# Decoder layer with multi-window attention, gated mixing and convolutional gated feed-forward

A Trainium2 kernel in Tile, and a series of changes to it. Each change is traced through the code, then its result is given.

The kernel handles 1056 tokens as three chunks of 352 columns, first normalising tokens in row tiles and transposing them into the feature-major pairs `hT`. Weight units stream through `raw` (two slots) and are split by ScalarE and another engine into high and low parts, so that each product is three TensorE matmuls per term into one of eight `bank` slots. Attention and sample work is interleaved through `beat`; the branches are then gated, mixed, projected and normalised again into `h2`, and a feed-forward loop over 32 units accumulates into `acc`. Most large tiles share tag `T` with 17 slots. Tile orders the engines from each tile's reads and writes, and a new tile waits until a slot of its tag is released.

## The inputs

The reference program's inputs, by name, type and shape:

~~~text
x_prompt: float32 [1, 1024, 1024]
x_sample: float32 [8, 4, 1024]
cache_a_kv: float32 [1, 8, 128, 2, 2, 64]
cache_b1_kv: float32 [1, 8, 128, 2, 4, 64]
cache_b2_kv: float32 [1, 8, 512, 2, 4, 64]
cache_b3_kv: float32 [1, 8, 2048, 2, 4, 64]
state_conv: float32 [1, 8, 2, 4096]
w_in: float32 [1, 1024, 5120]
sinks_a: float32 [1, 8]
w_branch_a: float32 [1, 512, 1024]
w_branch_b: float32 [1, 256, 1024]
w_out: float32 [1, 1024, 1024]
norm_mix_pre: float32 [1, 1024]
norm_mix_post: float32 [1, 1024]
norm_ffn_pre: float32 [1, 1024]
norm_ffn_post: float32 [1, 1024]
w_up: float32 [1, 1024, 8192]
conv_w: float32 [1, 3, 4096]
conv_b: float32 [1, 4096]
w_down: float32 [1, 4096, 1024]
~~~

## The kernel

This version passes the check below. Parts that the changes do not touch are left out, as marked.

~~~python
from collections import deque
from contextlib import ExitStack
import numpy as np
import concourse.bass as bass
import concourse.tile as tile
from concourse import mybir
from concourse._compat import with_exitstack
F32 = mybir.dt.float32
F32R = mybir.dt.float32r
AF = mybir.ActivationFunctionType
OP = mybir.AluOpType
AX = mybir.AxisListType
PSUM = bass.MemoryType.PSUM
D = 1024
SEQ = 1024
NS = 32
T = SEQ + NS
CH = 352
NCH = 3
KT = D // 128
FT = 32
BIG = 1e30
EPS = 1e-6
GROUPS = ((128, 1), (512, 4), (2048, 16))
def natural(t, g, pos):
    if g < 2:
        return t[:, pos:pos + 128]
    if g == 2:
        r, i = divmod(pos, 256)
        return t[:, 0:SEQ].rearrange("p (i r) -> p r i", r=4)[:, r, i:i + 128]
    s = pos // 64
    return t[:, 0:SEQ].rearrange("p (j s) -> p s j", s=16)[:, s:s + 2, :]
def split(t, g, pos):
    return t.rearrange("p (s j) -> p s j", s=2) if g == 3 else t
@with_exitstack
def trunk(ctx, tc, a):
    nc = tc.nc
    pe, act, dve, pool, sp = nc.tensor, nc.scalar, nc.vector, nc.gpsimd, nc.sync
    ctx.enter_context(tc.manual_schedule())
    const = ctx.enter_context(tc.tile_pool(name="const", bufs=1))
    wpool = ctx.enter_context(tc.tile_pool(name="wpool", bufs=1))
    cpool = ctx.enter_context(tc.tile_pool(name="cpool", bufs=1))
    tpool = ctx.enter_context(tc.tile_pool(name="tpool", bufs=1))
    spool = ctx.enter_context(tc.tile_pool(name="spool", bufs=1))
    psum = ctx.enter_context(tc.tile_pool(name="psum", bufs=8, space=PSUM))
    dram = ctx.enter_context(tc.tile_pool(name="dram", bufs=1, space=bass.MemoryType.DRAM))
    def T_(name, dt=F32, n=T):
        return tpool.tile([128, n], dt, name=name, tag="T", bufs=17, padded_shape=[128, 1074])
    def bank(name="bank", dt=F32):
        return psum.tile([128, 512], dt, name=name, tag="bank")
    def C_(name):
        return cpool.tile([128, KT, CH], F32R, name=name, tag="C", bufs=6)
    ident = const.tile([128, 128], F32, name="ident")
    gfp = const.tile([128, KT], F32, name="gfp")
    small = {}
    def tiny(name, n=1, bufs=4):
        return spool.tile([128, n], F32, name=name, tag=f"tiny_{name}", bufs=bufs, padded_shape=[128, max(n, 3)])
    def as32(ap):
        return ap.bitcast(F32)
    def w_load(src, n=1024):
        raw = wpool.tile([128, n], F32, name="raw", tag="raw", bufs=2, padded_shape=[128, 1024])
        sp.dma_start(raw, src)
        return raw
    def w_split(raw, tiles=None, eng=None):
        n = raw.shape[1]
        if tiles is None:
            h = wpool.tile([128, n], F32R, name="wh", tag="W", bufs=6, padded_shape=[128, 1024])
            l = wpool.tile([128, n], F32R, name="wl", tag="W", bufs=6, padded_shape=[128, 1024])
        else:
            h, l = tiles
        act.copy(h, raw)
        (eng or pool).tensor_tensor(l, raw, as32(h), op=OP.subtract)
        return h, l
    class Stream:
        def __init__(self, units, eng):
            self.units, self.eng = units, eng
            self.raw, self.hl = {}, {}
        def load(self, i):
            if i < len(self.units) and i not in self.raw:
                src, n, mk = self.units[i]
                self.raw[i] = w_load(src, n)
        def cut(self, i, eng=None, ahead=True):
            if i < len(self.units) and i not in self.hl:
                self.load(i)
                mk = self.units[i][2]
                self.hl[i] = w_split(self.raw[i], mk() if mk else None, eng or self.eng)
                if ahead:
                    self.load(i + 1)
                    self.load(i + 2)
        def get(self, i):
            self.cut(i)
            return self.hl[i]
    def rstd_of(ssq, rows):
        n = ssq.shape[1]
        v, s, r, t = (tiny(x, n, 2) for x in "vsrt")
        p = slice(rows[0], rows[1])
        dve.tensor_scalar(v[p], ssq[p], 1.0 / D, EPS, op0=OP.mult, op1=OP.add)
        act.activation(s[p], v[p], AF.Sqrt)
        dve.reciprocal(r[p], s[p])
        dve.tensor_tensor(t[p], r[p], r[p], op=OP.mult)
        dve.tensor_tensor(t[p], t[p], v[p], op=OP.mult)
        dve.tensor_scalar(t[p], t[p], -0.5, 1.5, op0=OP.mult, op1=OP.add)
        dve.tensor_tensor(r[p], r[p], t[p], op=OP.mult)
        return r
    def row(name):
        g = T_("row_" + name, n=D)
        src = a[name]
        sp.dma_start(g, bass.AP(tensor=src.tensor, offset=src.offset, ap=[[0, 128], [1, D]]))
        return g
    def to_features(xn, rows, hh, hl, c0):
        r0, r1 = rows
        n = r1 - r0
        for half in range(2):
            p = bank("tr")
            pv = p.rearrange("p (k t) -> p k t", k=4)
            for k in range(4):
                kk = 4 * half + k
                pe.transpose(pv[:, k, :n], xn[r0:r1, kk * 128:(kk + 1) * 128], ident[r0:r1, r0:r1])
            oh = hh[:, 4 * half:4 * half + 4, c0:c0 + n]
            ol = hl[:, 4 * half:4 * half + 4, c0:c0 + n]
            act.copy(oh, pv[:, :, :n])
            dve.tensor_tensor(ol, pv[:, :, :n], as32(oh), op=OP.subtract)
    hT = [(C_("hh"), C_("hl")) for _ in range(NCH)]
    xs = {}
    def load_x(c):
        for i in range(3):
            n = 96 if i == 2 else 128
            t0 = c * CH + i * 128
            x = xs[c, i] = T_("x", n=D)
            sp.dma_start(x[:n], a["x"][t0:t0 + n])
    ssqs = {}
    def first_square(c, i):
        n = 96 if i == 2 else 128
        if i == 0:
            ssqs[c] = tiny("ssq", 3, 2)
            dve.memset(ssqs[c], 1.0)
        scr = T_("scr", n=D)
        act.activation(scr[:n], xs[c, i][:n], AF.Square, accum_out=ssqs[c][:n, i:i + 1])
        if i == 2:
            ssqs[c] = rstd_of(ssqs[c], (0, 128))
    def first_scale(c, i, gain):
        n = 96 if i == 2 else 128
        x = xs[c, i]
        dve.scalar_tensor_tensor(x[:n], x[:n], ssqs[c][:n, i:i + 1], gain[:n], op0=OP.mult, op1=OP.mult)
    def first_turn(c, i):
        n = 96 if i == 2 else 128
        to_features(xs.pop((c, i)), (0, n), *hT[c], i * 128)
    def product(ps, terms, mid=None, late=False):
        mm = []
        for wh, wl, xh, xl in terms:
            mm += [(wh, xh), (wl, xh), (wh, xl)]
        if late:
            mm = mm[0::3] + mm[1::3] + mm[2::3]
        for i, (w, x) in enumerate(mm):
            if mid is not None and i == len(mm) // 2:
                mid()
            pe.matmul(ps, lhsT=w, rhs=x, start=(i == 0), stop=(i == len(mm) - 1))
    def unit_terms(hl, xh, xl, nk=KT, k0=0):
        h, l = (t.rearrange("p (k c) -> p k c", c=128) for t in hl)
        return [(h[:, k0 + k], l[:, k0 + k], xh[:, k], xl[:, k]) for k in range(nk)]
    p1 = ExitStack()
    w1 = p1.enter_context(tc.tile_pool(name="w1", bufs=1))
    cfgs = [("a", 0, 0)] + [("b", g, hp) for g in (3, 2, 1) for hp in range(2)]
    order = []
    for kind, g, hp in cfgs:
        if kind == "a":
            order += [(5, "v", kind, g, hp), (4, "k", kind, g, hp)] + [(j, "q", kind, 0, j) for j in range(4)]
        else:
            o = (g - 1) * 2 + hp
            order += [(18 + o, "v", kind, g, hp), (12 + o, "k", kind, g, hp), (6 + o, "q", kind, g, hp)]
    units = [(a["w_in"][ct], 1024, None) for ct, *_ in order]
    tab_order = [(kind, g, hp) for _, what, kind, g, hp in order if what == "q"]
    ab_of = {}
    seq2 = []
    def add2(kind, j):
        seq2.append((kind, j))
        units.append((a["w_in"][24 + j] if kind == "ga" else a["w_in"][32 + j], 1024, None)
                     if kind != "y" else (a["w_ab"][j], 768, None))
    for j in (0, 1):
        add2("ga", j)
        add2("gb", j)
    for x in (("y", 0), ("ga", 2), ("y", 1), ("gb", 2), ("ga", 3), ("gb", 3)):
        add2(*x)
    for j in range(2, KT):
        add2("y", j)
        if j + 3 < KT:
            add2("ga", j + 2)
            add2("gb", j + 2)
# ... lines 189 to 191 left out
    nsink = const.tile([128, 8], F32, name="nsink")
    psink = const.tile([128, 8], F32, name="psink")
    sink_s = const.tile([128, 4], F32, name="sink_s")
    sk = a["sinks"]
    def load_sinks():
        sp.dma_start(psink, bass.AP(tensor=sk.tensor, offset=sk.offset, ap=[[0, 128], [1, 8]]))
        for i in range(2):
            for h in range(4):
                sp.dma_start(sink_s[32 * h:32 * h + 32, i:i + 1],
                             bass.AP(tensor=sk.tensor, offset=sk.offset + 4 * i + h, ap=[[0, 32], [1, 1]]))
        dve.tensor_scalar(nsink, psink, -1.0, None, op0=OP.mult)
        dve.tensor_scalar(sink_s[:, 2:4], sink_s[:, 0:2], -1.0, None, op0=OP.mult)
    qkv_s = dram.tile([48, NS, 64], F32, name="qkv_s")
    o_a = [None] * 4
    run = [None, None]
    def perm_cols(dst, g, c):
        n = CH if c < 2 else CH - NS
        t0 = c * CH
        if g < 2:
            return dst[:, t0:t0 + n], (lambda s: s[:, 0:n])
        d = 4 if g == 2 else 16
        v = dst[:, 0:SEQ].rearrange("p (r i) -> p r i", r=d)[:, :, t0 // d:(t0 + n) // d]
        return v, (lambda s: s[:, 0:n].rearrange("p (i r) -> p r i", r=d))
    flip = [0]
    def evac(dst, src, scale=None, eng=None):
        flip[0] = (flip[0] + 1) % 3
        if eng == "act" or (eng is None and flip[0]):
            act.activation(dst, src, AF.Copy, scale=1.0 if scale is None else scale)
        elif scale is None:
            dve.tensor_copy(dst, src)
        else:
            dve.tensor_scalar(dst, src, scale, None, op0=OP.mult)
    def store_prompt(t, g, hp, kv):
        if g == 0:
            sp.dma_start(a["p_a"][kv], t[:, 896:1024])
        elif g == 1:
            sp.dma_start(a["p_1"][hp, kv], t[:, 896:1024])
        elif g == 2:
            sp.dma_start(a["p_2"][hp, kv].rearrange("p (r i) -> p r i", r=4),
                           t[:, 0:SEQ].rearrange("p (r i) -> p r i", r=4)[:, :, 128:256])
        else:
            sp.dma_start(a["p_3"][hp, kv], t[:, 0:SEQ])
    def store_sample(ct, kind, what, g, hp, st):
        p = bank("trs")
        pe.transpose(p[:NS, :128], st, ident)
        r = w1.tile([NS, 128], F32, name="srow", tag="srow", bufs=1)
        act.copy(r, p[:NS, :128])
        act.dma_start(qkv_s[2 * ct:2 * ct + 2].rearrange("h t d -> t h d"), r.rearrange("t (h d) -> t h d", h=2))
        if what != "q":
            o = a[("s_a", "s_1", "s_2", "s_3")[g]]
            win = o.shape[1]
            kv = 0 if what == "k" else 1
            act.dma_start(o[:, win - 4:win, kv, hp * 128:(hp + 1) * 128], r)
    def v_tokens(vT):
        vt = T_("vtok", n=SEQ)
        for half in range(2):
            p = bank("trv")
            for i in range(4):
                o = (4 * half + i) * 128
                pe.transpose(p[:, i * 128:(i + 1) * 128], vT[:, o:o + 128], ident)
            evac(vt[:, half * 512:(half + 1) * 512], p)
        return vt
# ... lines 254 to 256 left out
    def slot(g, i):
        return (i % 2) * 4 + i // 2 if g == 2 else i
    def stat_ap(t, g, s=0):
        if g == 3:
            return bass.AP(tensor=t.tensor, offset=t.offset + 4 * s, ap=[[64, 64], [8, 8], [1, 4]])
        ap = [[16, 128], [2048, 2], [1, 16]] if g == 2 else [[4, 128], [512, 8], [1, 4]]
        return bass.AP(tensor=t.tensor, offset=t.offset, ap=ap)
    def store_stat(g, hp, t):
        d = stats[g, hp] = dram.tile([SEQ, 4], F32, name=f"stat{g}{hp}")
        if g == 3:
            for s in range(2):
                sp.dma_start(stat_ap(d, 3, s), t[64 * s:64 * s + 64])
        else:
            sp.dma_start(stat_ap(d, 2), t.rearrange("p (e r) x -> p e (r x)", e=2))
    def load_stat(g, hp):
        if g == 3:
            return
        d = stats[g + 1, hp]
        t = past[hp] = w1.tile([128, 8, 4], F32, name="past", tag="past", bufs=2)
        sp.dma_start(t.rearrange("p (e r) x -> p e (r x)", e=2) if g == 2 else t, stat_ap(d, g))
    def attention(n, kind, g, hp, q, k, vt):
# ... lines 278 to 297 left out
        if kind == "b":
            had = past.pop(hp, None)
            if g > 1:
                out = w1.tile([128, 8, 4], F32, name="stat", tag="stat", bufs=2)
        def scores(i):
            s = st[i] = dict(kb=blocks[i])
            nk = 128 * len(blocks[i])
            S = [bank("S") for _ in range(2)]
# ... lines 306 to 311 left out
            P = s["P"] = w1.tile([128, 2, nk], F32, name="P", tag="P", bufs=3, padded_shape=[128, 2, 256])
# ... lines 313 to 334 left out
        def scale(i):
# ... lines 336 to 344 left out
            if old is not None:
# ... lines 346 to 354 left out
                wb = s["wb"] = w1.tile([128, 2, 64], F32, name="wb", tag="wb", bufs=2)
# ... lines 356 to 358 left out
        def turn(i):
            s = st[i]
            m = len(s["kb"])
            PT = bank("PT")
            for h in range(2):
                for j in range(m):
                    o = (h * m + j) * 128
                    pe.transpose(PT[:, o:o + 128], s["P"][:, h, j * 128:(j + 1) * 128], ident)
            yield 0.22 * m
            n = 256 * m
            PTs = s["PTs"] = w1.tile([128, n], F32, name="PTs", tag="PTs", bufs=2, padded_shape=[128, 512])
            act.copy(PTs, PT[:, :n])
        def values(i):
            s = st[i]
            m = len(s["kb"])
            O = s["O"] = bank("O")
# ... lines 375 to 397 left out
    flying = []
    waiting = deque()
    RANK = (2, 0, 1, 3)
    def attention_step():
        cost = 0.0
        if not waiting and nexts:
            waiting.extend(attention(*nexts.popleft()))
        if waiting:
            i, stages = waiting.popleft()
            flying.append([i, stages, 0])
        parts = []
# ... lines 409 to 421 left out
    def load_tab(n):
        if n < len(tab_order) and n not in tabs:
            kind, g, hp = tab_order[n]
            tabs[n] = tab = w1.tile([128, 2, 256], F32, name="tab", tag="tab", bufs=2)
            w = 128 if g == 3 else 256
            ti = hp if kind == "a" else 4 + (g - 1) * 2 + hp
            sp.dma_start(tab[:, :, :w], a["tab_p"][ti, :, :, :w])
    SO = {}
    def sample_group(si, cts, g):
        KC = 8
        qs = w1.tile([128, 64], F32, name="qs", tag="qs", bufs=2)
        kn = w1.tile([128, 2, 4, 64], F32, name="kn", tag="kn", bufs=1)
        base, d0 = qkv_s.tensor, qkv_s.offset
        HS = NS * 64
# ... lines 436 to 445 left out
        tab = w1.tile([128, 132], F32, name="stab", tag="stab", bufs=1)
        sp.dma_start(tab, a["tab_s"][si])
        S = w1.tile([128, 132], F32, name="sS", tag="sS", bufs=1)
        NC = 128 // KC
        tiles = {}
        def load(x, i):
            t = w1.tile([128, KC, 64], F32, name="kv", tag="kv", bufs=6)
            sp.dma_start(t, a["kv_s"][si, x, :, i * KC:(i + 1) * KC])
            tiles[x, i] = t
# ... lines 455 to 482 left out
        o = const.tile([128, 64], F32, name=f"so{si}", tag=f"so{si}")
# ... lines 484 to 487 left out
        def gather(t):
            part = w1.tile([128, 64], F32, name="part", tag="part", bufs=2)
            dve.tensor_reduce(part, t.rearrange("p k d -> p d k"), axis=AX.X, op=OP.add)
            dve.tensor_tensor(o, o, part, op=OP.add)
# ... lines 492 to 503 left out
    sa = const.tile([128, 2, 64], F32, name="sa")
    sb = const.tile([128, 2, 64], F32, name="sb")
    def cut_tile(src, name, n=T):
        h, l = T_(name + "h", F32R), T_(name + "l", F32R)
        act.copy(h[:, 0:n], src[:, 0:n])
        dve.tensor_tensor(l[:, 0:n], src[:, 0:n], as32(h[:, 0:n]), op=OP.subtract)
        return h, l
# ... lines 511 to 526 left out
    def sample_b():
# ... lines 528 to 556 left out
        for hp in range(2):
            for x in range(2):
                r, cs = slice(64 * x, 64 * x + 64), slice(32 * (2 * hp + x), 32 * (2 * hp + x) + 32)
                h, l = OB[hp]
                dve.tensor_tensor(l[r, SEQ:T], p[r, cs], as32(h[r, SEQ:T]), op=OP.subtract)
        yield 0.0
    copies = []
# ... lines 564 to 569 left out
    copies.append((a["s_a"][:, 0:124], a["cache_a"][:, 4:128]))
    copies = deque(copies)
    def copy_rows():
        if copies:
            o, s = copies.popleft()
            sp.dma_start(o, s)
    aux2 = deque()
    ends = deque()
    due = []
    OA, OB = [], []
    credit = [0.0, 0.0]
    def beat(us, ratio=1.0, ratio2=1.4):
        credit[0] = min(credit[0] + us * ratio, us)
        if credit[0] > 0 and (flying or waiting or nexts):
            credit[0] -= attention_step()
        elif ends and not (flying or waiting or nexts):
            ends.popleft()()
        credit[1] = min(credit[1] + us * ratio2, 2 * us)
        while aux2 and credit[1] > 0:
            try:
                credit[1] -= next(aux2[0])
            except StopIteration:
                aux2.popleft()
    warm = tiny("warm", 1, 1)
    dve.memset(warm, 1.0)
    act.activation(warm, warm, AF.Sqrt)
    load_x(0)
    g0 = row("g_mix_pre")
    sp.dma_start(ident, a["ident"])
    ws.load(0)
    ws.load(1)
    load_x(1)
    for i in range(3):
        first_square(0, i)
    pool.tensor_tensor(xs[0, 1], xs[0, 1], g0, op=OP.mult)
    ws.cut(0, pool)
    first_scale(0, 0, g0)
    first_scale(0, 2, g0)
    act.activation(xs[0, 1], xs[0, 1], AF.Copy, scale=ssqs[0][:, 1:2])
    first_turn(0, 0)
    first_turn(0, 1)
    first_turn(0, 2)
    ws.cut(1, pool)
    for i in range(3):
        first_square(1, i)
    load_x(2)
    load_tab(0)
    norms = deque()
    for x in range(12):
        norms.append([])
        c, y = divmod(x, 6)
        if y < 2:
            norms[-1] += [lambda c=c, i=i: first_scale(c + 1, i, g0) for i in ((0, 1), (2,))[y]]
        elif y < 5:
            norms[-1].append(lambda c=c, y=y: first_turn(c + 1, y - 2))
        if 3 <= x < 6:
            norms[-1].append(lambda x=x: first_square(2, x - 3))
    norms[-1].append(load_sinks)
    kvq = {}
    DT = 12 * 0.1495
    def finish_unit(ct, what, kind, g, hp, dst, stt):
# ... lines 631 to 638 left out
        else:
            nexts.append((hp if kind == "a" else 10 - 2 * g + hp, kind, g, hp, dst, kvq["k"], kvq["v"]))
            if kind == "a" and hp == 3:
                for i in range(2):
                    aux2.append(sample_group(i, ((i, 2), (8 + i, 0), (10 + i, 0)), 0))
                aux2.append(sample_a())
            elif kind == "b" and hp == 1:
                o = 4 * (g - 1)
                aux2.append(sample_group(1 + g, ((12 + o, 1), (24 + o, 1), (36 + o, 1)), g))
                if g == 1:
                    aux2.append(sample_b())
    later = deque()
    def next_norm():
        for step in norms.popleft() if norms else ():
            step()
    sched = [(u, c) for c in range(NCH) for u in range(3)]
    sched += [(u, c) for u in range(3, len(order)) for c in range(NCH)]
    live = {}
    for n, (u, c) in enumerate(sched):
        ct, what, kind, g, hp = order[u]
        hl = ws.get(u)
        if c == 0:
            live[u] = (T_(what + "T", n=SEQ), w1.tile([128, NS], F32, name="stt", tag="stt", bufs=3))
        dst, stt = live[u]
        ps = bank("dense")
        pc = ps[:, 0:CH]
        product(pc, unit_terms(hl, *hT[c]), (lambda: beat(DT)) if n > 5 else next_norm, n < 6 and u == 0)
        d, sh = perm_cols(dst, g, c)
        sc = -0.125 if what == "q" else None
        evac(d, sh(pc), sc)
        if c == 2:
            evac(stt, pc[:, CH - NS:CH], sc)
        if n < 6:
            next_norm()
        if n == 0:
            ws.cut(2, pool)
        if n == 7 or (n >= 9 and c == 0):
            ws.cut(3 if n == 7 else u + 1)
            if u >= 3:
                ws.cut(u + 2)
        while later:
            later.popleft()()
        beat(DT)
        if n % 6 == 5:
            copy_rows()
        if c == 2:
            later.append(lambda z=(ct, what, kind, g, hp, dst, stt): finish_unit(*z))
    u0 = len(order)
    sig = {}
    mixed = None
    mpool = None
    def end_branch(hp):
        OB.append(cut_tile(run[hp], "ob", SEQ))
        run[hp] = None
    ends += [lambda: end_branch(0), lambda: end_branch(1)]
    raw_sig = deque()
    def end_sig():
        k = raw_sig.popleft()
        act.activation(sig[k], sig[k], AF.Sigmoid)
    wo = {}
    def wo_next():
        if len(wo) < KT:
            k = (len(wo) + 3) % KT
            tl = (T_("woh", F32R, D), T_("wol", F32R, D)) if k > 2 else None
            wo[k] = w_split(w_load(a["w_out"][k]), tl, dve)
    def token_tile(i):
        c, s = divmod(i, 3)
        return c * CH + (0, 128, 224)[s], (32 if s == 2 else 0)
    def cut_mixed(i):
        t0, _ = token_tile(i)
        h, l = T_("mh", F32R, D), T_("ml", F32R, D)
        h, l = (t.rearrange("p (k t) -> p k t", k=KT) for t in (h, l))
        src = mixed[:, :, t0:t0 + 128]
        act.copy(h, src)
        pool.tensor_tensor(l, src, as32(h), op=OP.subtract)
        return h, l
    visits = [(n, range(NCH)) for n in range(len(seq2))]
    i = seq2.index(("y", 0))
    assert seq2[i:i + 3] == [("y", 0), ("ga", 2), ("y", 1)]
    visits[i:i + 3] = [(i, (0, 1)), (i + 1, range(NCH)), (i + 2, (0, 1)), (i, (2,)), (i + 2, (2,))]
    fed = u0 + 1
    for n, cols in visits:
        kind, j = seq2[n]
        hl = ws.get(u0 + n)
        while later:
            later.popleft()()
        if kind == "y" and j < 2:
            while flying or waiting or nexts or ends or (2 in cols and aux2):
                beat(1.0)
            while raw_sig:
                end_sig()
            if j:
                due.append(True)
            if j == 0 and 2 in cols:
                p1.close()
                mpool = ctx.enter_context(tc.tile_pool(name="mpool", bufs=1))
                mixed = mpool.tile([128, KT, T], F32, name="mixed", tag="M")
        if kind != "y":
            sig[kind, j] = T_("sig")
        for c in cols:
            cs = slice(c * CH, (c + 1) * CH)
            if kind != "y":
                ps = bank("dense")[:, 0:CH]
                product(ps, unit_terms(hl, *hT[c]), lambda: beat(DT, ratio2=1.75))
                if c == 0:
                    raw = bool(flying or waiting or nexts)
                act.activation(sig[kind, j][:, cs], ps, AF.Copy if raw else AF.Sigmoid)
                if raw and c == 2:
                    raw_sig.append((kind, j))
                beat(DT, ratio2=1.75)
                if raw_sig and not (flying or waiting or nexts):
                    end_sig()
                if (kind, j, c) == ("ga", 2, 1):
                    due.append(True)
            else:
                h, l = (t.rearrange("p (k c) -> p k c", c=128) for t in hl)
                pa = bank("dense")[:, 0:CH]
                product(pa, [(h[:, k], l[:, k], OA[k][0][:, cs], OA[k][1][:, cs]) for k in range(4)])
                beat(DT, ratio2=1.75)
                pb = bank("dense")[:, 0:CH]
                product(pb, [(h[:, 4 + k], l[:, 4 + k], OB[k][0][:, cs], OB[k][1][:, cs]) for k in range(2)])
                beat(DT / 2, ratio2=1.75)
                if j == KT - 1:
                    m = mixed[:, j, cs]
                    if c == 0:
                        y7 = T_("y7")
                    act.copy(m, pa)
                    act.copy(y7[:, cs], pb)
                else:
                    sga, sgb = sig["ga", j][:, cs], sig["gb", j][:, cs]
                    dve.tensor_tensor(sga, pa, sga, op=OP.mult)
                    dve.tensor_tensor(sgb, pb, sgb, op=OP.mult)
                    if mixed is not None:
                        cs = slice(0 if len(cols) == 1 else c * CH, (c + 1) * CH)
                        pool.tensor_tensor(mixed[:, j, cs], sig["ga", j][:, cs], sig["gb", j][:, cs], op=OP.add)
            if kind == "gb" and j == KT - 1:
                m = mixed[:, j, cs]
                dve.tensor_tensor(m, m, sig["ga", j][:, cs], op=OP.mult)
                dve.tensor_tensor(y7[:, cs], y7[:, cs], sig["gb", j][:, cs], op=OP.mult)
                dve.tensor_tensor(m, m, y7[:, cs], op=OP.add)
            if c == cols[0] and (kind, j) != ("ga", 2) and (j, cols) != (0, (2,)):
                fed += 1
                ws.cut(fed)
            if (n, c) == (len(seq2) - 1, 1):
                mhl = cut_mixed(0)
            if n >= len(seq2) - 2:
                wo_next()
                if c == 1:
                    wo_next()
        if n % 2:
            copy_rows()
    x2d = dram.tile([T, D], F32, name="x2d")
    while len(wo) < KT:
        wo_next()
    gpost = row("g_mix_post")
    gpre = row("g_ffn_pre")
    h2 = []
    def post(i, ps, x):
        t0, r0 = token_tile(i)
        c, s = divmod(i, 3)
        p = slice(r0, 128)
        sq = tiny("sq", 6, 2)
        junk = bank("junk")
        for half in range(2):
            act.activation(junk, ps[half], AF.Square, accum_out=sq[:, half:half + 1])
        ssq = tiny("ssq", 1, 2)
        dve.tensor_tensor(ssq, sq[:, 0:1], sq[:, 1:2], op=OP.add)
        r = rstd_of(ssq, (0, 128))
        for half in range(2):
            hs = slice(512 * half, 512 * half + 512)
            dve.scalar_tensor_tensor(ps[half], ps[half], r, gpost[:, hs], op0=OP.mult, op1=OP.mult)
        for half in range(2):
            hs = slice(512 * half, 512 * half + 512)
            dve.tensor_tensor(x[:, hs], x[:, hs], ps[half], op=OP.add)
        (act if i == 8 else sp).dma_start(x2d[t0 + r0:t0 + 128], x[p])
        sq2 = tiny("sq", 6, 2)
        for half in range(2):
            act.activation(junk, x[:, 512 * half:512 * half + 512], AF.Square, accum_out=sq2[:, half:half + 1])
        ssq2 = tiny("ssq", 1, 2)
        dve.tensor_tensor(ssq2, sq2[:, 0:1], sq2[:, 1:2], op=OP.add)
        r2 = rstd_of(ssq2, (0, 128))
        dve.scalar_tensor_tensor(x, x, r2, gpre, op0=OP.mult, op1=OP.mult)
        yield
        if s == 0:
            h2.append((C_("h2h"), C_("h2l")))
        hh, hl = h2[c]
        c0 = s * 128
        n = 128 - r0
        qs = []
        for half in range(2):
            q = bank("tr3")
            qs.append(q.rearrange("p (k t) -> p k t", k=4))
            for k in range(4):
                kk = 4 * half + k
                pe.transpose(qs[half][:, k], x[:, kk * 128:(kk + 1) * 128], ident)
        for half in range(2):
            ks = slice(4 * half, 4 * half + 4)
            act.copy(hh[:, ks, c0:c0 + n], qs[half][:, :, r0:])
        for half in range(2):
            ks = slice(4 * half, 4 * half + 4)
            dve.tensor_tensor(hl[:, ks, c0:c0 + n], qs[half][:, :, r0:], as32(hh[:, ks, c0:c0 + n]), op=OP.subtract)
        yield
    up_units = []
    for f in range(FT):
        up_units.append((a["w_up"][f], 1024, None))
        up_units.append((a["w_up"][FT + f], 1024, None))
        up_units.append((a["w_down"][f], 1024, lambda: (T_("wdh", F32R, D), T_("wdl", F32R, D))))
    us = Stream(up_units, pool)
    pend = deque()
    def load3(i):
        t0, _ = token_tile(i)
        x = T_("x3", n=D) if i % 3 == 2 else wpool.tile([128, D], F32, name="x3", tag="raw", bufs=2)
        sp.dma_start(x, a["x"][t0:t0 + 128])
        return x
    for i in range(9):
        t0, r0 = token_tile(i)
        x = x8 if i == 8 else load3(i)
        mh, ml = mhl
        if i + 1 < 9:
            mhl = cut_mixed(i + 1)
        ps = [bank("dense") for _ in range(2)]
        for n in range(KT):
            k = (n + 3) % KT if i == 0 else n
            h, l = wo[k]
            mm = [(mh, h, 0), (mh, h, 1), (mh, l, 0), (mh, l, 1), (ml, h, 0), (ml, h, 1)]
            for m, (s, w, half) in enumerate(mm):
                pe.matmul(ps[half], lhsT=s[:, k], rhs=w[:, 512 * half:512 * half + 512],
                          start=(n == 0 and m < 2), stop=(n == KT - 1 and m >= 4))
            if (i, n) == (8, 7):
                us.cut(1, None, False)
            if n == 4:
                if i == 8:
                    us.cut(0, None, False)
                    us.load(1)
                if len(pend) > 1:
                    next(pend.popleft())
        if i == 7:
            x8 = load3(8)
            us.raw[0] = T_("raw", n=D)
            sp.dma_start(us.raw[0], us.units[0][0])
        pend.append(post(i, ps, x))
        next(pend[-1])
        if i < 7:
            copy_rows()
    us.load(2)
    cws = T_("cws", n=FT * 20)
    cw = cws[:, 0:FT * 4].rearrange("p (f x) -> p f x", x=4)
    sp.dma_start(cw, a["conv"])
    stc = cws[:, FT * 4:FT * 20].rearrange("p (f x) -> p f x", x=16)
    sp.dma_start(stc, a["state"])
    sp.dma_start(gfp, a["g_ffn_post"])
    ncv = T_("ncv", n=FT * 18).rearrange("p (f x) -> p f x", x=18)
    acc = mpool.tile([128, KT, T], F32, name="acc", tag="M")
    uhl = {}
    def down(f, ct, c):
        cs = slice(c * CH, (c + 1) * CH)
        uh, ul = uhl[f]
        wh, wl = us.hl[3 * f + 2]
        ws_ = slice(ct * 128, (ct + 1) * 128)
        ps = bank("dense")[:, 0:CH]
        product(ps, [(wh[:, ws_], wl[:, ws_], uh[:, cs], ul[:, cs])])
        if f == 0:
            act.copy(acc[:, ct, cs], ps)
        else:
            dve.tensor_tensor(acc[:, ct, cs], ps, acc[:, ct, cs], op=OP.add)
    def gate(cv, us_, c, ps):
        n = CH if c < 2 else CH - NS
        dve.tensor_tensor(us_[:, c * CH:c * CH + n], ps[:, :n], cv[:, c * CH:c * CH + n], op=OP.mult)
        if c == 2:
            gs = cv[:, 1026:1072]
            gs = bass.AP(tensor=gs.tensor, offset=gs.offset, ap=[list(gs.ap[0]), [6, 8], [1, 4]])
            dve.tensor_tensor(us_[:, SEQ:T].rearrange("p (b s) -> p b s", s=4),
                              ps[:, n:].rearrange("p (b s) -> p b s", s=4), gs, op=OP.mult)
    todo = deque()
    for f in range(FT):
        at, cv = T_("a", n=1074), T_("cv", n=1072)
        us_ = T_("u")
        fr = at[:, 1026:1074].rearrange("p (b s) -> p b s", s=6)
        pool.memset(at[:, 0:2], 0.0)
        pool.tensor_copy(fr[:, :, 0:2], stc[:, f].rearrange("p (b s) -> p b s", s=2))
        held, ready = deque(), False
        turns = [(p, c) for p in range(2) for c in range(NCH)]
        if f == 0:
            turns[2:4] = turns[3], turns[2]
        for part, c in turns:
            hl = us.get(3 * f + part)
            cs = slice(c * CH, (c + 1) * CH)
            n = CH if c < 2 else CH - NS
            if pend and (f, part, c) in ((0, 0, 1), (0, 0, 2)):
                next(pend.popleft())
            ps = bank("dense")[:, 0:CH]
            product(ps, unit_terms(hl, *h2[c]))
            ready = ready or (part, c) == (0, 2)
            if part == 0:
                act.copy(at[:, 2 + c * CH:2 + c * CH + n], ps[:, :n])
                if c == 2:
                    act.copy(fr[:, :, 2:6], ps[:, n:].rearrange("p (b s) -> p b s", s=4))
                    w = [cw[:, f, x:x + 1] for x in range(4)]
                    dve.tensor_scalar(cv, at[:, 0:1072], w[0], w[3], op0=OP.mult, op1=OP.add)
                    dve.scalar_tensor_tensor(cv, at[:, 1:1073], w[1], cv, op0=OP.mult, op1=OP.add)
                    dve.scalar_tensor_tensor(cv, at[:, 2:1074], w[2], cv, op0=OP.mult, op1=OP.add)
                    act.activation(cv, cv, AF.Gelu_apprx_tanh)
                    pool.tensor_copy(ncv[:, f, 0:2], at[:, 1024:1026])
                    pool.tensor_copy(ncv[:, f, 2:18].rearrange("p (b s) -> p b s", s=2), fr[:, :, 4:6])
            else:
                held.append((c, ps))
            while held and ready:
                gate(cv, us_, *held.popleft())
            for _ in range(4):
                if todo:
                    down(*todo.popleft())
            nxt = {(0, 0): 1, (0, 1): 2, (1, 0): 3}.get((part, c))
            if nxt:
                us.cut(3 * f + nxt)
        uh, ul = T_("uh", F32R), T_("ul", F32R)
        act.copy(uh, us_)
        dve.tensor_tensor(ul, us_, as32(uh), op=OP.subtract)
        uhl[f] = (uh, ul)
        if f < FT - 2:
            todo += [(f, ct, c) for ct in range(KT) for c in range(NCH)]
        if f % 2:
            copy_rows()
        if f == FT - 2:
            sp.dma_start(a["ncv"][:, :f], ncv[:, :f])
    sp.dma_start(a["ncv"][:, FT - 2:], ncv[:, FT - 2:])
    while copies:
        copy_rows()
    ones = tiny("ones", 1, 1)
    dve.memset(ones, 1.0)
    xs4 = {}
    def load4(i):
        t0, r0 = token_tile(i)
        xs4[i] = T_("x4", n=D)
        sp.dma_start(xs4[i], x2d[t0:t0 + 128])
    def final(c, sqs):
        ss = bank("ss")
        for s in range(3):
            t0 = (0, 128, 224)[s]
            for n, sq in enumerate(sqs):
                pe.matmul(ss[:, s:s + 1], lhsT=sq[:, t0:t0 + 128], rhs=ones, start=(n == 0), stop=(n == len(sqs) - 1))
        r = rstd_of(ss[:, 0:3], (0, 128))
        yield
        for s in range(3):
            t0, r0 = token_tile(3 * c + s)
            x = xs4.pop(3 * c + s)
            for half in range(2):
                p = bank("fin")
                for k in range(4):
                    pe.transpose(p[:, k * 128:(k + 1) * 128], acc[:, 4 * half + k, t0:t0 + 128], ident)
                hs = slice(512 * half, 512 * half + 512)
                dve.scalar_tensor_tensor(x[:, hs], p, r[:, s:s + 1], x[:, hs], op0=OP.mult, op1=OP.add)
            sp.dma_start(a["y"][t0 + r0:t0 + 128], x[r0:])
            yield
    for i in range(3):
        load4(i)
    step = iter(())
    for c in range(NCH):
        cs = slice(c * CH, (c + 1) * CH)
        sqs = []
        for ct in range(KT):
# ... lines 999 to 1004 left out
            sq = wpool.tile([128, CH], F32, name="sq", tag="W", bufs=6, padded_shape=[128, 1024])
# ... lines 1006 to 1028 left out
    def put(valid, d, slope):
        return np.where(valid, slope * d.astype(np.float32), big).astype(np.float32)
# ... lines 1031 to 1062 left out
def _layout(inp):
# ... lines 1064 to 1070 left out
    w = np.concatenate([w[:, cols], w[:, 512:]], axis=1)
    def units(m):
        kt = m.shape[0] // 128
        return cc(m.reshape(kt, 128, -1, 128).transpose(2, 1, 0, 3)).reshape(-1, 128, kt * 128)
# ... lines 1075 to 1104 left out
_OUTS = {
# ... lines 1106 to 1109 left out
def build(nc, d):
    a = {}
    for n, v in d.items():
        a[n] = nc.dram_tensor(f"in_{n}", v.shape, mybir.dt.from_np(v.dtype), kind="ExternalInput").ap()
    for n, s in _OUTS.items():
        a[n] = nc.dram_tensor(f"out_{n}", s, F32, kind="ExternalOutput").ap()
    with tile.TileContext(nc) as tc:
        trunk(tc, a)
# ... lines 1118 to 1137 left out
def kernel(**inputs):
    import concourse.bacc as _bacc
    from concourse.bass_utils import run_bass_kernel_spmd as _run
    d = _layout(inputs)
    nc = _bacc.Bacc("TRN2", target_bir_lowering=False, num_devices=1)
    build(nc, d)
    r = _run(nc, [{f"in_{n}": v for n, v in d.items()}], core_ids=[0])
    return _returned({n: r.results[0][f"out_{n}"] for n in _OUTS})
~~~

## The check

Each version is built for the chip and then run in the instruction-level simulator with its race detector on. The run must end, and the outputs must be finite and agree with the reference within bounds. A version can fail by a data race (a PSUM bank conflict among them), a semaphore race, a deadlock, NaN or inf, wrong values, a read of memory that it has not written, or a refusal by the build. The simulator fills memory that was never written with NaN and refuses most reads of bytes that still belong to an earlier tile. Tile gives a tile its slot at its first write; tiles of one tag take their slots in the order in which the code first writes them, while other ready work may be reordered; a deadlock over slots is found when the kernel is built.

## Change 1, to the kernel above

~~~diff
--- before.py
+++ after.py
@@ -613,7 +613,6 @@
     for i in range(3):
         first_square(1, i)
     load_x(2)
-    load_tab(0)
     norms = deque()
     for x in range(12):
         norms.append([])
@@ -864,8 +863,6 @@
             for m, (s, w, half) in enumerate(mm):
                 pe.matmul(ps[half], lhsT=s[:, k], rhs=w[:, 512 * half:512 * half + 512],
                           start=(n == 0 and m < 2), stop=(n == KT - 1 and m >= 4))
-            if (i, n) == (8, 7):
-                us.cut(1, None, False)
             if n == 4:
                 if i == 8:
                     us.cut(0, None, False)
@@ -901,14 +898,6 @@
             act.copy(acc[:, ct, cs], ps)
         else:
             dve.tensor_tensor(acc[:, ct, cs], ps, acc[:, ct, cs], op=OP.add)
-    def gate(cv, us_, c, ps):
-        n = CH if c < 2 else CH - NS
-        dve.tensor_tensor(us_[:, c * CH:c * CH + n], ps[:, :n], cv[:, c * CH:c * CH + n], op=OP.mult)
-        if c == 2:
-            gs = cv[:, 1026:1072]
-            gs = bass.AP(tensor=gs.tensor, offset=gs.offset, ap=[list(gs.ap[0]), [6, 8], [1, 4]])
-            dve.tensor_tensor(us_[:, SEQ:T].rearrange("p (b s) -> p b s", s=4),
-                              ps[:, n:].rearrange("p (b s) -> p b s", s=4), gs, op=OP.mult)
     todo = deque()
     for f in range(FT):
         at, cv = T_("a", n=1074), T_("cv", n=1072)
@@ -916,7 +905,6 @@
         fr = at[:, 1026:1074].rearrange("p (b s) -> p b s", s=6)
         pool.memset(at[:, 0:2], 0.0)
         pool.tensor_copy(fr[:, :, 0:2], stc[:, f].rearrange("p (b s) -> p b s", s=2))
-        held, ready = deque(), False
         turns = [(p, c) for p in range(2) for c in range(NCH)]
         if f == 0:
             turns[2:4] = turns[3], turns[2]
@@ -928,7 +916,6 @@
                 next(pend.popleft())
             ps = bank("dense")[:, 0:CH]
             product(ps, unit_terms(hl, *h2[c]))
-            ready = ready or (part, c) == (0, 2)
             if part == 0:
                 act.copy(at[:, 2 + c * CH:2 + c * CH + n], ps[:, :n])
                 if c == 2:
@@ -941,9 +928,12 @@
                     pool.tensor_copy(ncv[:, f, 0:2], at[:, 1024:1026])
                     pool.tensor_copy(ncv[:, f, 2:18].rearrange("p (b s) -> p b s", s=2), fr[:, :, 4:6])
             else:
-                held.append((c, ps))
-            while held and ready:
-                gate(cv, us_, *held.popleft())
+                dve.tensor_tensor(us_[:, c * CH:c * CH + n], ps[:, :n], cv[:, c * CH:c * CH + n], op=OP.mult)
+                if c == 2:
+                    gs = cv[:, 1026:1072]
+                    gs = bass.AP(tensor=gs.tensor, offset=gs.offset, ap=[list(gs.ap[0]), [6, 8], [1, 4]])
+                    dve.tensor_tensor(us_[:, SEQ:T].rearrange("p (b s) -> p b s", s=4),
+                                      ps[:, n:].rearrange("p (b s) -> p b s", s=4), gs, op=OP.mult)
             for _ in range(4):
                 if todo:
                     down(*todo.popleft())
~~~

The change drops the early `load_tab(0)` and `us.cut(1, None, False)`, and replaces the `held`/`gate` deferral with multiplications issued straight after each `part` 1 product. Two things are to be checked: whether `cv` is fully written before every multiplication that reads it, in the order `turns` has at `f == 0`, and whether `us.hl[1]` is ready, with `raw` and `W` slots available, before its first product.

At `f == 0`, `turns[2:4] = turns[3], turns[2]` makes the order (0,0), (0,1), (1,0), (0,2), (1,1), (1,2). Every write of `cv`, the three `dve` operations and the Gelu, stands under `if c == 2` inside `if part == 0`, so all of them come in turn four. The new `else` branch multiplies at once: turn three reads `cv[:, c * CH:c * CH + n]` with `c` 0, columns 0 to 351, when no line has written them. A dependency cannot hold a read back for a write that comes later in the code.

`us.load(1)` is issued at `i == 8`, `n == 4`, into the `raw` slot that tile 6's `x3` leaves after its transposes in the same step. Turn (0,0) ends with `us.cut(1)`, and the six `W` tiles of `wo[0]` to `wo[2]` have their last reads at `i == 8`. Unit 1 is therefore split before turn three needs it.

`cv` is a fresh `T` tile, so turn three reads bytes that still belong to an earlier tile. A chip would multiply 352 columns by those leftovers.

Verdict: it reads memory that it has not written, or goes out of bounds.

Result: the version read memory that it had not written, or went out of bounds.

~~~text
RuntimeError: Attempt to read data for sbuf tensor cv_8987 (id: 1123) accessed memory that's potentially conflicting with
  - raw_8826 (line 48, id: 1088)
~~~

## Change 2, to the kernel above

~~~diff
--- before.py
+++ after.py
@@ -131,7 +131,8 @@
     ssqs = {}
     def first_square(c, i):
         n = 96 if i == 2 else 128
-        if i == 0:
+        first = i == 0 or (c, i) == (0, 1)
+        if first:
             ssqs[c] = tiny("ssq", 3, 2)
             dve.memset(ssqs[c], 1.0)
         scr = T_("scr", n=D)
@@ -599,19 +600,25 @@
     ws.load(0)
     ws.load(1)
     load_x(1)
-    for i in range(3):
-        first_square(0, i)
+    hot = w1.tile([128, 512], F32, name="hot", tag="PTs", bufs=2)
+    dve.memset(hot, 0.0)
+    for i in range(12):
+        pe.matmul(bank("hot"), lhsT=hot[:, 0:128], rhs=hot, start=True, stop=True)
+    first_square(0, 0)
+    first_scale(0, 0, g0)
+    first_square(0, 1)
     pool.tensor_tensor(xs[0, 1], xs[0, 1], g0, op=OP.mult)
-    ws.cut(0, pool)
-    first_scale(0, 0, g0)
+    first_square(0, 2)
+    first_turn(0, 0)
     first_scale(0, 2, g0)
     act.activation(xs[0, 1], xs[0, 1], AF.Copy, scale=ssqs[0][:, 1:2])
-    first_turn(0, 0)
+    ws.cut(0, pool)
     first_turn(0, 1)
     first_turn(0, 2)
+    first_square(1, 0)
     ws.cut(1, pool)
-    for i in range(3):
-        first_square(1, i)
+    first_square(1, 1)
+    first_square(1, 2)
     load_x(2)
     load_tab(0)
     norms = deque()
~~~

The change adds twelve `hot` matmuls, reorders the opening normalisation of chunk 0 tile by tile, and gives tiles 1 and 2 a fresh `ssqs[0]`. Two things are to be checked: whether `hot` and its banks take and free their `PTs` and `bank` slots without blocking later tiles, and whether `ssqs[0]` holds the reciprocal root for tile 0 when `first_scale(0, 0, g0)` reads it.

`hot` has 512 columns, the size of a `PTs` tile, and takes one of that tag's two slots. Only the twelve matmuls read it, and the slot is free after the last. Each `bank("hot")` is written with `start=True` and read by nothing, so it returns when its own matmul completes, and twelve tiles pass through eight slots. Nothing behind them is blocked.

`first_square(0, 0)` sets a new `ssqs[0]` to 1.0, and `accum_out` puts the sum of 1024 squares in column 0. `first_square` calls `rstd_of` only under `if i == 2`, so the next call, `first_scale(0, 0, g0)`, multiplies tile 0 by that plain sum. `first_square(0, 1)` then meets `(c, i) == (0, 1)` and binds a fresh tile; the root taken in `first_square(0, 2)` belongs to that one. It serves tiles 1 and 2 only.

Tokens 0 to 127 enter `hT[0]` with the sum of squares in place of the reciprocal root of their mean. `store_prompt` writes all 1024 positions of group 3 to `a["p_3"]`, and attention carries the error on into `a["y"]`: ordered, but wrong values.

Verdict: it gives wrong values.

Result: the version gave wrong values.

~~~text
output 0 (1, 1024, 1024): relative error 1.048e+00 (under 2e-2 is asked for); farthest at (0, 985, 947): -5.926469326019287 for 4.490619659423828
output 1 (8, 4, 1024): relative error 1.793e-06 (under 2e-2 is asked for); farthest at (0, 1, 139): -2.4828145503997803 for -2.4827959537506104
output 2 (1, 1, 128, 2, 2, 64): relative error 6.408e-07 (under 2e-2 is asked for); farthest at (0, 0, 25, 0, 0, 57): 2.215360403060913 for 2.215355396270752
output 3 (1, 8, 128, 2, 2, 64): relative error 8.373e-08 (under 2e-2 is asked for); farthest at (0, 3, 127, 1, 1, 37): 2.343135356903076 for 2.3431382179260254
output 4 (1, 1, 128, 2, 4, 64): relative error 6.376e-07 (under 2e-2 is asked for); farthest at (0, 0, 112, 1, 1, 36): 3.1337966918945312 for 3.133803129196167
[cut]
~~~

## Change 3, to the kernel above

~~~diff
--- before.py
+++ after.py
@@ -131,12 +131,13 @@
     ssqs = {}
     def first_square(c, i):
         n = 96 if i == 2 else 128
-        if i == 0:
+        first = i == 0 or (c, i) == (0, 1)
+        if first:
             ssqs[c] = tiny("ssq", 3, 2)
             dve.memset(ssqs[c], 1.0)
         scr = T_("scr", n=D)
         act.activation(scr[:n], xs[c, i][:n], AF.Square, accum_out=ssqs[c][:n, i:i + 1])
-        if i == 2:
+        if i == 2 or (c, i) == (0, 0):
             ssqs[c] = rstd_of(ssqs[c], (0, 128))
     def first_scale(c, i, gain):
         n = 96 if i == 2 else 128
@@ -599,19 +600,25 @@
     ws.load(0)
     ws.load(1)
     load_x(1)
-    for i in range(3):
-        first_square(0, i)
+    hot = w1.tile([128, 512], F32, name="hot", tag="PTs", bufs=2)
+    dve.memset(hot, 0.0)
+    for i in range(12):
+        pe.matmul(bank("hot"), lhsT=hot[:, 0:128], rhs=hot, start=True, stop=True)
+    first_square(0, 0)
+    first_scale(0, 0, g0)
+    first_square(0, 1)
     pool.tensor_tensor(xs[0, 1], xs[0, 1], g0, op=OP.mult)
-    ws.cut(0, pool)
-    first_scale(0, 0, g0)
+    first_square(0, 2)
+    first_turn(0, 0)
     first_scale(0, 2, g0)
     act.activation(xs[0, 1], xs[0, 1], AF.Copy, scale=ssqs[0][:, 1:2])
-    first_turn(0, 0)
+    ws.cut(0, pool)
     first_turn(0, 1)
     first_turn(0, 2)
+    first_square(1, 0)
     ws.cut(1, pool)
-    for i in range(3):
-        first_square(1, i)
+    first_square(1, 1)
+    first_square(1, 2)
     load_x(2)
     load_tab(0)
     norms = deque()
~~~

The change adds twelve `hot` matmuls, normalises tile 0 of chunk 0 with its own `rstd_of` call, and gives tiles 1 and 2 a fresh `ssqs[0]`. Two things are to be checked: whether each scaling in chunk 0 reads the reciprocal root of its own tile from `ssqs[0]`, and whether the `ssq`, `r` and `PTs` slots are released before their next tiles need them.

`first_square(0, 0)` fills column 0 of a first `ssq` tile and, through `(c, i) == (0, 0)`, replaces `ssqs[0]` by `rstd_of` of it. `first_scale(0, 0, g0)` follows directly and reads column 0 of that root. `first_square(0, 1)` binds a second `ssq` tile, set to 1.0, and fills column 1; `first_square(0, 2)` fills column 2 and takes the root. The `act` copy for tile 1 and `first_scale(0, 2, g0)` come later and read columns 1 and 2. The columns left at 1.0 give finite roots that nobody reads. The square of tile 1 and its gain product keep their order, since `pool` multiplies `xs[0, 1]` after the square.

`ssq` has two slots. Chunk 1's tile is the third, and the first was last read by `rstd_of`'s opening `dve.tensor_scalar`. Tag `r` also has two: chunk 1's root is the third, written in `first_square(1, 2)`, and the first root's last reader was `first_scale(0, 0, g0)`. `hot` holds one of two `PTs` slots until its twelfth matmul, and its unread banks return one by one. Each slot comes free from work issued earlier.

Verdict: it passes the check.

Result: the version passed the check.

## Change 4, to the kernel above

~~~diff
--- before.py
+++ after.py
@@ -613,7 +613,6 @@
     for i in range(3):
         first_square(1, i)
     load_x(2)
-    load_tab(0)
     norms = deque()
     for x in range(12):
         norms.append([])
@@ -793,6 +792,17 @@
     gpost = row("g_mix_post")
     gpre = row("g_ffn_pre")
     h2 = []
+    def token_tile(i):
+        c, s = divmod(i, 3)
+        return c * CH + (0, 128, 224)[s], (32 if s == 2 else 0)
+    def cut_mixed(i):
+        t0, _ = token_tile(i)
+        h, l = T_("mh", F32R, D), T_("ml", F32R, D)
+        h, l = (t.rearrange("p (k t) -> p k t", k=KT) for t in (h, l))
+        src = mixed[:, :, t0:t0 + 128]
+        act.copy(h, src)
+        (pool if i else dve).tensor_tensor(l, src, as32(h), op=OP.subtract)
+        return h, l
     def post(i, ps, x):
         t0, r0 = token_tile(i)
         c, s = divmod(i, 3)
@@ -810,7 +820,7 @@
         for half in range(2):
             hs = slice(512 * half, 512 * half + 512)
             dve.tensor_tensor(x[:, hs], x[:, hs], ps[half], op=OP.add)
-        (act if i == 8 else sp).dma_start(x2d[t0 + r0:t0 + 128], x[p])
+        sp.dma_start(x2d[t0 + r0:t0 + 128], x[p])
         sq2 = tiny("sq", 6, 2)
         for half in range(2):
             act.activation(junk, x[:, 512 * half:512 * half + 512], AF.Square, accum_out=sq2[:, half:half + 1])
@@ -844,15 +854,12 @@
         up_units.append((a["w_up"][FT + f], 1024, None))
         up_units.append((a["w_down"][f], 1024, lambda: (T_("wdh", F32R, D), T_("wdl", F32R, D))))
     us = Stream(up_units, pool)
+    mhl = cut_mixed(0)
     pend = deque()
-    def load3(i):
-        t0, _ = token_tile(i)
+    for i in range(9):
+        t0, r0 = token_tile(i)
         x = T_("x3", n=D) if i % 3 == 2 else wpool.tile([128, D], F32, name="x3", tag="raw", bufs=2)
         sp.dma_start(x, a["x"][t0:t0 + 128])
-        return x
-    for i in range(9):
-        t0, r0 = token_tile(i)
-        x = x8 if i == 8 else load3(i)
         mh, ml = mhl
         if i + 1 < 9:
             mhl = cut_mixed(i + 1)
@@ -864,23 +871,14 @@
             for m, (s, w, half) in enumerate(mm):
                 pe.matmul(ps[half], lhsT=s[:, k], rhs=w[:, 512 * half:512 * half + 512],
                           start=(n == 0 and m < 2), stop=(n == KT - 1 and m >= 4))
-            if (i, n) == (8, 7):
-                us.cut(1, None, False)
-            if n == 4:
-                if i == 8:
-                    us.cut(0, None, False)
-                    us.load(1)
-                if len(pend) > 1:
-                    next(pend.popleft())
-        if i == 7:
-            x8 = load3(8)
-            us.raw[0] = T_("raw", n=D)
-            sp.dma_start(us.raw[0], us.units[0][0])
+            if n == 4 and len(pend) > 1:
+                next(pend.popleft())
+        if i == 8:
+            us.load(0)
+            us.cut(0)
         pend.append(post(i, ps, x))
         next(pend[-1])
-        if i < 7:
-            copy_rows()
-    us.load(2)
+        copy_rows()
     cws = T_("cws", n=FT * 20)
     cw = cws[:, 0:FT * 4].rearrange("p (f x) -> p f x", x=4)
     sp.dma_start(cw, a["conv"])
~~~

The change redefines `token_tile` and `cut_mixed` later, calls `cut_mixed(0)` there too, and moves the last x load, the first `us` loads and the final `x2d` store. Two things are to be checked: whether tag `T` has slots for both `cut_mixed(0)` results, and whether the `raw` loads from `us.cut(0)`, queued on `sp` before `post(8)`'s store, can obtain slots without a circular wait.

The first `cut_mixed(0)` stands where it stood, and its pair now feeds no matmul: the `act` copy and the `pool` subtraction are its only accesses, after which both slots return. At the second call `T` holds ten `woh` and `wol` tiles for `k` 3 to 7, plus `gpost` and `gpre`. The pair makes 14, the next tile's pair 16, and an `x3` with `i % 3 == 2` makes 17 of 17. `load_tab(0)` concerns `w1`, closed well before.

At `i == 8` `raw` holds the `x3` of tiles 6 and 7. Tile 6's transposes are issued at `n == 4`, so `us.load(0)` gets that slot. Unit 2's load needs tile 7's slot, whose last readers are the transposes in turn (0,1) of `f == 0`. `post(8)`'s store queues behind it, and `dve`'s last scaling of tile 8 waits for the store.

Tile 7's transposes need none of that. Its `x` was finished in `post(7)`; on `pe` only turn (0,0) intervenes, using unit 0 and `h2[0]`; tile 8's banks are read before the store matters. They run, and the chain unwinds.

Verdict: it passes the check.

Result: the version passed the check.

## Change 5, on top of change 4

~~~diff
--- before.py
+++ after.py
@@ -79,14 +79,13 @@
             if i < len(self.units) and i not in self.raw:
                 src, n, mk = self.units[i]
                 self.raw[i] = w_load(src, n)
-        def cut(self, i, eng=None, ahead=True):
+        def cut(self, i, eng=None):
             if i < len(self.units) and i not in self.hl:
                 self.load(i)
                 mk = self.units[i][2]
                 self.hl[i] = w_split(self.raw[i], mk() if mk else None, eng or self.eng)
-                if ahead:
-                    self.load(i + 1)
-                    self.load(i + 2)
+                self.load(i + 1)
+                self.load(i + 2)
         def get(self, i):
             self.cut(i)
             return self.hl[i]
@@ -700,17 +699,6 @@
             k = (len(wo) + 3) % KT
             tl = (T_("woh", F32R, D), T_("wol", F32R, D)) if k > 2 else None
             wo[k] = w_split(w_load(a["w_out"][k]), tl, dve)
-    def token_tile(i):
-        c, s = divmod(i, 3)
-        return c * CH + (0, 128, 224)[s], (32 if s == 2 else 0)
-    def cut_mixed(i):
-        t0, _ = token_tile(i)
-        h, l = T_("mh", F32R, D), T_("ml", F32R, D)
-        h, l = (t.rearrange("p (k t) -> p k t", k=KT) for t in (h, l))
-        src = mixed[:, :, t0:t0 + 128]
-        act.copy(h, src)
-        pool.tensor_tensor(l, src, as32(h), op=OP.subtract)
-        return h, l
     visits = [(n, range(NCH)) for n in range(len(seq2))]
     i = seq2.index(("y", 0))
     assert seq2[i:i + 3] == [("y", 0), ("ga", 2), ("y", 1)]
@@ -778,8 +766,6 @@
             if c == cols[0] and (kind, j) != ("ga", 2) and (j, cols) != (0, (2,)):
                 fed += 1
                 ws.cut(fed)
-            if (n, c) == (len(seq2) - 1, 1):
-                mhl = cut_mixed(0)
             if n >= len(seq2) - 2:
                 wo_next()
                 if c == 1:
@@ -899,14 +885,6 @@
             act.copy(acc[:, ct, cs], ps)
         else:
             dve.tensor_tensor(acc[:, ct, cs], ps, acc[:, ct, cs], op=OP.add)
-    def gate(cv, us_, c, ps):
-        n = CH if c < 2 else CH - NS
-        dve.tensor_tensor(us_[:, c * CH:c * CH + n], ps[:, :n], cv[:, c * CH:c * CH + n], op=OP.mult)
-        if c == 2:
-            gs = cv[:, 1026:1072]
-            gs = bass.AP(tensor=gs.tensor, offset=gs.offset, ap=[list(gs.ap[0]), [6, 8], [1, 4]])
-            dve.tensor_tensor(us_[:, SEQ:T].rearrange("p (b s) -> p b s", s=4),
-                              ps[:, n:].rearrange("p (b s) -> p b s", s=4), gs, op=OP.mult)
     todo = deque()
     for f in range(FT):
         at, cv = T_("a", n=1074), T_("cv", n=1072)
@@ -914,7 +892,6 @@
         fr = at[:, 1026:1074].rearrange("p (b s) -> p b s", s=6)
         pool.memset(at[:, 0:2], 0.0)
         pool.tensor_copy(fr[:, :, 0:2], stc[:, f].rearrange("p (b s) -> p b s", s=2))
-        held, ready = deque(), False
         turns = [(p, c) for p in range(2) for c in range(NCH)]
         if f == 0:
             turns[2:4] = turns[3], turns[2]
@@ -926,7 +903,6 @@
                 next(pend.popleft())
             ps = bank("dense")[:, 0:CH]
             product(ps, unit_terms(hl, *h2[c]))
-            ready = ready or (part, c) == (0, 2)
             if part == 0:
                 act.copy(at[:, 2 + c * CH:2 + c * CH + n], ps[:, :n])
                 if c == 2:
@@ -939,9 +915,12 @@
                     pool.tensor_copy(ncv[:, f, 0:2], at[:, 1024:1026])
                     pool.tensor_copy(ncv[:, f, 2:18].rearrange("p (b s) -> p b s", s=2), fr[:, :, 4:6])
             else:
-                held.append((c, ps))
-            while held and ready:
-                gate(cv, us_, *held.popleft())
+                dve.tensor_tensor(us_[:, c * CH:c * CH + n], ps[:, :n], cv[:, c * CH:c * CH + n], op=OP.mult)
+                if c == 2:
+                    gs = cv[:, 1026:1072]
+                    gs = bass.AP(tensor=gs.tensor, offset=gs.offset, ap=[list(gs.ap[0]), [6, 8], [1, 4]])
+                    dve.tensor_tensor(us_[:, SEQ:T].rearrange("p (b s) -> p b s", s=4),
+                                      ps[:, n:].rearrange("p (b s) -> p b s", s=4), gs, op=OP.mult)
             for _ in range(4):
                 if todo:
                     down(*todo.popleft())
~~~

The change removes the `ahead` parameter, the earlier `token_tile` and `cut_mixed` with their call, and replaces the `held`/`gate` deferral with immediate multiplications. Two things are to be checked: whether every remaining use of `cut`, `token_tile`, `cut_mixed` and `mhl` meets a matching earlier definition, and whether `cv` is written before each multiplication that reads it, in the order `turns` has at `f == 0`.

In the version it starts from, every remaining call, such as `ws.cut(0, pool)`, `us.cut(0)` and `us.cut(3 * f + nxt)`, passes at most two arguments, so `ahead` was always true there. `token_tile` and `cut_mixed` are defined after `h2 = []`, before `post`, and `mhl = cut_mixed(0)` stands before the loop that reads `mhl`. The removed early call produced a pair that no matmul read. Every name meets its definition.

At `f == 0` the swap `turns[2:4] = turns[3], turns[2]` gives (0,0), (0,1), (1,0), (0,2), (1,1), (1,2). `cv` gets its first write from `dve.tensor_scalar(cv, at[:, 0:1072], ...)` under `part == 0` and `c == 2`, which is turn four. The multiplication now stands directly in the `else` branch, so turn three issues it with `c` 0 and reads `cv[:, 0:352]`.

No earlier write exists for that read to wait on. `cv` is a fresh tile of tag `T`, so the 352 columns are bytes that still belong to an earlier tile. On a chip too, `us_` would get the product with those leftovers instead of the Gelu values.

Verdict: it reads memory that it has not written, or goes out of bounds.

Result: the version read memory that it had not written, or went out of bounds.

~~~text
RuntimeError: Attempt to read data for sbuf tensor cv_8989 (id: 1123) accessed memory that's potentially conflicting with
  - woh_7842 (line 48, id: 949)
~~~
